# A change to a kernel

A Trainium2 kernel in raw Bass. Each change is traced through the code before it is run; then its result is given, and at the end why.

## The inputs

From the reference program:

~~~python
D_MODEL = 1024
BATCH = 1
SEQ = 256
DEPTH = 1
LRU_WIDTH = 512
LRU_BLOCKS = 8
LRU_BD = LRU_WIDTH // LRU_BLOCKS
LRU_C = 8.0
CONV_W = 4
DIFF_HEADS = 4
DIFF_HD = 64
DIFF_QBLK = 128
SWA_HEADS = 8
SWA_KV_HEADS = 2
SWA_GROUP = SWA_HEADS // SWA_KV_HEADS
SWA_HD = 64
WINDOW = 128
SWA_BLK = WINDOW
N_BRANCHES = 3
BRANCH_WIDTH = 512
REL_BUCKETS = 32
REL_MAX_DIST = 128
N_ATTN_HEADS = DIFF_HEADS + SWA_HEADS
N_EXPERTS = 32
TOP_K = 4
D_FF = 1024
SWIGLU_LIMIT = 7.0
SWIGLU_ALPHA = 1.702
MOE_BLK = 128
NORM_EPS = 1e-6
NEG_INF = -1e30
IN_SPLITS = (LRU_WIDTH, LRU_WIDTH,
             DIFF_HEADS * 2 * DIFF_HD, DIFF_HEADS * 2 * DIFF_HD, DIFF_HEADS * 2 * DIFF_HD,
             SWA_HEADS * SWA_HD, SWA_KV_HEADS * SWA_HD, SWA_KV_HEADS * SWA_HD,
             N_BRANCHES * D_MODEL)
IN_WIDTH = sum(IN_SPLITS)
MEM_LEN = 256
SSM_WIDTH = 512
SSM_GROUP = 16
SSM_GROUPS = SSM_WIDTH // SSM_GROUP
SSM_STATE = 64
DSA_HEADS = 8
DSA_HEAD_DIM = 64
IDX_HEADS = 4
IDX_DIM = 64
def setup_inputs(seed=0):
    out = dict(first_inputs(seed))
    for name, value in second_inputs(seed + 1).items():
        if name != "x":
            out[name + "_2"] = value
    return out
def setup_inputs(seed=0):
    import zlib
    import numpy as np
    out = dict(_drawn_inputs(seed))
    spreads = {}
    factors = {'norm_mix': 3.009,
     'lru_ba': 8.0,
     'lru_bx': 8.0,
     'diff_qnorm': 3.5,
     'diff_knorm': 8.0,
     'diff_subln': 3.221,
     'swa_qnorm': 6.079,
     'swa_knorm': 4.982,
     'swa_sinks': 5.72,
     'b1': 4.225,
     'b2': 5.015,
     'g_mem_2': 8.0,
     'lam_re_2': 200.0,
     'c_re_2': 175.616,
     'g_q_2': 30.292,
     'g_k_2': 28.281,
     'g_qm_2': 8.0,
     'g_km_2': 8.0,
     'b_expert_2': 34.092,
     'lam_im_2': 64.0,
     'log_dt_2': 64.0,
     'b_re_2': 64.0,
     'b_im_2': 64.0,
     'c_im_2': 64.0,
     'w_glu_2': 4.536,
     'g_ffn_2': 6.79,
     'b_group_2': 8.0}
    for name, (base, spread) in spreads.items():
        noise = np.random.default_rng([zlib.crc32(name.encode()), seed]).standard_normal(out[name].shape)
        drawn = base * np.exp(spread * noise) if base else spread * noise
        out[name] = jnp.asarray(drawn.astype(out[name].dtype))
    for name, factor in factors.items():
        out[name] = (out[name] * factor).astype(out[name].dtype)
    return out
~~~

## The kernel

This version passes the check below. Parts that the changes do not touch are left out, as marked.

~~~python
import math
from contextlib import ExitStack
import numpy as np
import concourse.bass as bass
from concourse import mybir
ALU = mybir.AluOpType
ACT = mybir.ActivationFunctionType
F32 = mybir.dt.float32
I32 = mybir.dt.int32
AX = mybir.AxisListType.X
NSLOT = 7
SLOT = 4096
NEG = -1.0e30
LOW = -3.0e38
NE = 32
# ... lines 16 to 21 left out
ALL = (0, 1, 2, 3, 4, 5, 6, 7)
# ... lines 23 to 44 left out
        self.e, self.sem, self.n, self.met = e, sem, 0, {}
    def wait_ge(self, sem, value):
        if self.met.get(id(sem), 0) < value:
            self.e.wait_ge(sem, value)
            self.met[id(sem)] = value
# ... lines 50 to 57 left out
    def mark(self):
        return (self.sem, self.n)
def bc(ap, axis, shape):
    return ap.unsqueeze(axis).to_broadcast(shape)
def kpn(w):
    return w.rearrange("(k p) n -> p k n", p=128)
# ... lines 64 to 72 left out
def build(nc, a, out, ctx):
    sem = lambda name: ctx.enter_context(nc.semaphore(name))
    s_pe, s_act, s_dve, s_pool = (sem(n) for n in ("s_pe", "s_act", "s_dve", "s_pool"))
# ... lines 76 to 78 left out
        sem(n) for n in ("s_rt", "s_b1", "s_b2", "s_pos", "s_ssm", "s_bc", "s_r2", "s_out"))
# ... lines 80 to 85 left out
    psum = ctx.enter_context(nc.psum_tensor("ps", [128, 4096], F32))
    banks = [psum[:, 512 * i:512 * i + 512] for i in range(8)]
    gd = nc.dram_tensor("bias_rows", (12, 384), F32).ap()
    pe, act, dve, pool, got, wts, slot, bank = (Marks(0) for _ in range(8))
    read = Marks((s_pe, 0))
    tables = (pe, act, dve, pool, got, wts, slot, bank, read)
    def A(off, *shape, part=None):
        n = int(np.prod(shape))
        return cut(ar[:, off:off + n] if part is None else ar[part[0]:part[1], off:off + n], shape)
    def RG_(i, off, *shape):
        n = int(np.prod(shape))
        return cut(ring[:, i * SLOT + off:i * SLOT + off + n], shape)
    def ps(*name):
        return banks[bank[name if len(name) > 1 else name[0]]]
# ... lines 100 to 104 left out
    XV, XNV, YV = A(X, 2, 1024), A(XN, 2, 1024), A(Y, 2, 1024)
    HV = A(HT, 8, 256)
    GM, GF = A(GMo, 1024), A(GFo, 1024)
    KMT, VM = A(KMTo, 4, 256), A(VMo, 2, 512)
    ident, j8, ones, iota, upper = (A(CST + 128 * i, 128) for i in range(5))
    VC = A(VCo, 128)
    CMB, RK, CO_, CNI = A(COL, 2, 32), A(COL + 64, 2, 32), A(COL + 128, 2, 32), A(COL + 192, 32)
# ... lines 112 to 120 left out
    A1, A2, cc, sp, spt, halfb = cols(8), cols(8), cols(8), cols(4), cols(4), cols(8)
# ... lines 122 to 126 left out
    FLG = [small[:, 100 + 2 * i:102 + 2 * i] for i in range(2)]
    rows, row_at = {}, [0]
# ... lines 129 to 141 left out
        rows[name] = row_at[0]
# ... lines 143 to 165 left out
    MEMT = A(Y, 8, 256)
# ... lines 167 to 183 stand in the diff
# ... lines 184 to 188 left out
    TAB = ring[:, 4 * SLOT:6 * SLOT].rearrange("p (j f n) -> p j f n", j=16, f=2)
# ... lines 190 to 202 left out
    MSK, RL, VAL, SCO = A(GMo + 960, 2, 256), A(8192, 4, 256), A(GMo + 1472, 256), A(GMo + 1728, 256)
    KD, KID = A(GMo + 1472, 2, 128), A(GMo + 1728, 2, 128)
    NJ = A(7168, 2048)
    W36, B36 = A(9216, 8, 36), A(9504, 36)
# ... lines 207 to 212 left out
    HALF = lambda h: slice(512 * h, 512 * h + 512)
    TB = lambda tb: slice(128 * tb, 128 * tb + 128)
    def fetcher(q, sems, done, tag=()):
        held, turn, count = [None] * NSLOT, {}, [0] * NSLOT
        def fetch(name, src, *shape, lane):
            k = turn.get(lane, 0)
            turn[lane] = k + 1
            i = lane[k % len(lane)]
            if held[i] is not None:
                q.wait_ge(done, pe[("free",) + held[i]])
            q.e.dma_start(RG_(i, 0, *shape), src).then_inc(sems[i], 16)
            count[i] += 16
            held[i] = tag + name
            slot[tag + name], wts[tag + name] = i, count[i]
        return fetch
    def sync(q):
        fetch = fetcher(q, s_w, s_pe)
# ... lines 230 to 237 left out
        for name, c0, n in (("xr", 0, 512), ("gr", 512, 512), ("dq", 1024, 512), ("dk", 1536, 512),
                            ("dv", 2048, 512), ("sq", 2560, 512), ("skv", 3072, 256)):
# ... lines 240 to 245 left out
        for h in range(2):
            fetch(("wo", 1, h), kpn(a["w_out"][0])[:, :, HALF(h)], 8, 512, lane=d1)
# ... lines 248 to 259 stand in the diff
            fetch((name,), w_in2[:, :, c0:c0 + n], 8, n, lane=d2)
# ... lines 261 to 263 left out
        for n in (2, 1, 0):
            for h in range(2):
                fetch(("up", n, h), kpn((a["w_up_ssm_2"], a["w_up_dsa_2"], a["w_up_mem_2"])[n][0])[:, :, HALF(h)],
                      4, 512, lane=d2)
# ... lines 268 to 279 stand in the diff
            q.e.dma_start(out[0, 128 * tb:128 * tb + 128, :], XV[:, tb, :]).then_inc(s_out, 16)
        q.wait_ge(s_out, 32)
    class Tensor:
        def __init__(self, t, sems, tag=()):
            self.t, self.sems, self.tag, self.held, self.turn = t, sems, tag, {}, {}
        def claim(self, *name, lane=ALL):
            name = name if len(name) > 1 else name[0]
            k = self.turn.get(lane, 0)
            self.turn[lane] = k + 1
            i = lane[k % len(lane)]
            if i in self.held:
                self.t.wait_ge(*read[self.held[i]])
            self.held[i] = name
            bank[name] = i
            return banks[i]
        def weights(self, *name):
            name = self.tag + name
            self.t.wait_ge(self.sems[slot[name]], wts[name])
            return slot[name]
        def free(self, *name):
            pe[("free",) + self.tag + name] = self.t.n
        def sums(self, o, pairs):
# ... lines 302 to 312 stand in the diff
        tensor_start(t, w)
# ... lines 314 to 319 left out
    def tensor_start(t, w):
# ... lines 321 to 328 left out
        def ada(p, h):
            i = w.weights("ada", p, h)
            W = RG_(i, 0, 8, 512)
# ... lines 332 to 384 left out
    def tensor_features(t, w, name, src=None):
        for k in range(8):
            b = w.claim(name, k)
            for tb in range(2):
                ins = t.e.transpose(b[:, TB(tb)], (XNV if src is None else src)[:, tb, TB(k)], ident)
            pe[name, k] = t(ins)
    def proj_f(t, w, name):
        W = RG_(w.weights(name), 0, 8, 512)
# ... lines 393 to 397 left out
        W = RG_(w.weights(name), 0, 8, n)
        for tb in range(2):
# ... lines 400 to 403 left out
        c, tb, half = i // 4, i // 2 % 2, i % 2
        if half == 0:
            w.claim("gate", blk, c, tb, lane=FILL)
        W = RG_(w.weights("gate", blk, c), 0, 8, 512)
# ... lines 408 to 495 left out
    def tensor_merge(t, w, blk, name, srcs, order):
        for n in order:
            t.wait_ge(s_dve, dve["branch", blk, n])
            for h in range(2):
                W = RG_(w.weights(name, n, h), 0, 4, 512)
# ... lines 501 to 507 left out
    def tensor_out(t, w, blk):
# ... lines 509 to 511 left out
        W = [RG_(w.weights("wo", blk, h), 0, 8, 512) for h in range(2)]
        for tb in range(2):
            for h in range(2):
                b = w.claim("wo", blk, tb, h)
                pe["wo", blk, tb, h] = w.sums(b[:, :], [(MT[:, k, TB(tb)], W[h][:, k, :]) for k in range(8)])
# ... lines 517 to 522 stand in the diff
        for tb in range(2):
            pe["rt", m, tb] = w.sums(b[:, 64 * tb:64 * tb + n], [(HV[:, k, TB(tb)], W[:, k, :]) for k in range(8)])
        for k in range(0, 8, 2):
# ... lines 526 to 532 stand in the diff
        w.sums(b[:, 0:32], [(upper, SEL[:, 0, :])])
        w.sums(b[:, 32:64], [(upper, SEL[:, 1, :]), (ones, SEL[:, 0, :])])
        pe["rk", m] = w.sums(b[:, 64:96], [(ones, SEL[:, 0, :]), (ones, SEL[:, 1, :])])
# ... lines 536 to 543 stand in the diff
            b = w.claim("hg", m, u, h, lane=lane)
            for k in range(4):
                pe["hg", m, u, h, k] = w.sums(b[:, TB(k)], [(XNV[:, tb, TB(4 * h + k)], SB[u % 2][:, tb, :])
# ... lines 547 to 556 stand in the diff
        tensor_features(t, w, "h2")
# ... lines 558 to 561 left out
        for tb in range(2):
# ... lines 563 to 566 left out
        for tb in range(2):
# ... lines 568 to 571 left out
        t.wait_ge(s_dve, dve["flag", 1])
# ... lines 573 to 629 stand in the diff
        tensor_features(t, w, "h3")
# ... lines 631 to 639 left out
        for i in range(2):
# ... lines 641 to 646 left out
            t.wait_ge(s_bc, got["bc"])
# ... lines 648 to 729 left out
        t.wait_ge(s_act, act["yg"])
        W = RG_(w.weights("glu"), 0, 4, 512)
# ... lines 732 to 737 left out
    def tensor_moe2(t, w):
        e = t.e
# ... lines 740 to 778 stand in the diff
    class Region:
        def __init__(self, q, m, sem_):
# ... lines 781 to 783 left out
            flag = FLG[m - 1][0:1, 0:1].bitcast(I32)
            q.wait_ge(s_dve, dve["flag", m])
# ... lines 786 to 790 left out
        def __exit__(self, *exc):
            if exc[0] is None:
                p_pe, p_act, p_dve, _ = past_sems[self.m - 1]
# ... lines 794 to 796 left out
    def sync_past1(q):
        p_pe, p_act, p_dve, p_w = past_sems[0]
# ... lines 799 to 806 left out
    def sync_past2(q):
        p_pe, p_act, p_dve, p_w = past_sems[1]
        with Region(q, 2, None) as r:
            fetch = fetcher(r, p_w, p_pe, ("past2",))
# ... lines 811 to 815 left out
    def down(t, w, m, x, nk, name):
        for h in range(2):
            W = RG_(w.weights(name, x, h), 0, nk, 512)
# ... lines 819 to 822 left out
    def tensor_past1(t):
        pe["end", 1] = t.n
# ... lines 825 to 831 stand in the diff
                for s in range(4):
                    W = RG_(w.weights("w1", x, s), 0, 8, 512)
                    for f in range(2):
                        b = w.claim("p1", x, 2 * s + f)
                        for par in range(2):
                            c0 = 256 * f + par
# ... lines 838 to 843 left out
                r.wait_ge(p_dve, dve["pa", 1, x])
                down(r, w, 1, x, 8, "w2")
            pe["past", 1] = r.n
    def tensor_past2(t):
        pe["end", 2] = t.n
        p_pe, p_act, p_dve, p_w = past_sems[1]
        with Region(t, 2, p_pe) as r:
            w = Tensor(r, p_w, ("past2",))
            for x in range(NE):
                for f in range(4):
                    W = [RG_(w.weights(nm, x), 0, 8, 512) for nm in ("w_gate_2", "w_up_2")]
# ... lines 855 to 860 left out
                r.wait_ge(p_dve, dve["pa", 2, x])
# ... lines 862 to 872 left out
    def vector_past1(q):
# ... lines 874 to 879 stand in the diff
                read["ph", k] = v.mark()
            dve["ph"] = n
            for x in range(NE):
                for f in range(8):
                    glu, lin, sg = TMP[f % 2]
# ... lines 885 to 897 left out
    def vector_past2(q):
        dve["end", 2] = q.n
        p_pe, p_act, p_dve, p_w = past_sems[1]
# ... lines 901 to 915 left out
    def scalar_past1(q):
        act["end", 1] = q.n
        p_pe, p_act, p_dve, p_w = past_sems[0]
        with Region(q, 1, p_act) as s:
            for x in range(NE):
                for f in range(8):
                    s.wait_ge(p_dve, dve["pglu", x, f])
# ... lines 923 to 926 left out
        p_pe, p_act, p_dve, p_w = past_sems[1]
# ... lines 928 to 944 left out
        for tb in range(2):
# ... lines 946 to 950 left out
        for tb in range(2):
# ... lines 952 to 963 left out
    def turned_v(v, name, dst, n, gain, after=None):
# ... lines 965 to 981 left out
        v(v.own.scalar_tensor_tensor(out=cc, in0=cc, scalar=1.0, in1=vcol("c", 0, 8), op0=ALU.add, op1=ALU.mult))
# ... lines 983 to 1033 left out
        for A_, nm, p in ((A1, "norm_mix", 0), (A2, "norm_ffn", 1)):
# ... lines 1035 to 1077 left out
        v(v.own.scalar_tensor_tensor(out=XR, in0=XR, scalar=1.0, in1=bc(sp, 2, [128, 4, 256]),
                                     op0=ALU.add, op1=ALU.mult))
        dve["rg"] = v.n
        v(v.own.scalar_tensor_tensor(out=XC, in0=IG, scalar=1.0, in1=XC, op0=ALU.add, op1=ALU.mult))
        v.wait_ge(s_act, act["aa"])
        v(v.own.tensor_tensor(IG, AA, AA, ALU.mult))
        dve["mult"] = v(v.own.scalar_tensor_tensor(out=XR, in0=IG, scalar=1.0, in1=XR, op0=ALU.add, op1=ALU.mult))
# ... lines 1085 to 1155 left out
        for tb in range(2):
# ... lines 1157 to 1179 left out
    def vector_ranks(v, m, cap):
        v(v.own.tensor_scalar(SEL, CMB, 0.0, None, ALU.not_equal))
        dve["sel", m] = v.n
        v.wait_ge(s_pe, pe["rk", m])
        b = ps("rk", m)
        rk = b[:, 0:64].rearrange("p (b n) -> p b n", b=2)
        v(v.own.tensor_scalar(CO_, rk, float(cap), None, ALU.is_ge))
        v(v.own.tensor_tensor(CO_, CO_, CMB, ALU.mult))
        v(v.own.scalar_tensor_tensor(out=RK, in0=rk, scalar=1.0, in1=SEL, op0=ALU.add, op1=ALU.mult))
        v(v.own.tensor_scalar(RK, RK, -1.0, None, ALU.add))
        if m == 1:
            v(v.own.tensor_copy(CNI.bitcast(I32), b[:, 64:96]))
        F = FLG[m - 1]
        v(v.own.tensor_reduce(F[:, 0:1], b[:, 64:96], AX, ALU.max))
# ... lines 1194 to 1218 stand in the diff
        v(v.own.reciprocal(rx, ssx))
        dve["xn2"] = scaled_rows(v, XNV, XV, rx)
# ... lines 1221 to 1227 left out
        for tb in range(2):
            v(v.own.max(TOP[:, tb, :], E[:, tb, :]))
        dve["nm", 1] = v(v.own.tensor_scalar(NM, TOP[:, :, 0], -1.0, None, ALU.mult))
        v(v.own.memset(TOP[:, :, 4:8], LOW))
        for tb in range(2):
# ... lines 1233 to 1235 left out
        v(v.own.tensor_tensor(CMB, CMB, E2[:, :, 0:32], ALU.mult))
        v(v.own.tensor_reduce(SM, CMB, AX, ALU.add))
# ... lines 1238 to 1244 stand in the diff
        for tb in range(2):
            for h in range(2):
                v.wait_ge(s_pe, pe["y0", tb, h])
# ... lines 1248 to 1275 stand in the diff
        v(v.own.tensor_scalar(k, k, MAGIC, None, ALU.add))
# ... lines 1277 to 1280 left out
    def vector_dense2(v):
        for tb in range(2):
# ... lines 1283 to 1305 left out
        own = KD
        v(v.own.tensor_tensor(own, PR.rearrange("p (b q) -> p b q", b=2), bc(ident, 1, [128, 2, 128]), ALU.mult))
        v(v.own.tensor_reduce(POS, own, AX, ALU.add))
        for tb in range(2):
# ... lines 1310 to 1360 left out
        w1, w2 = (NJ[:, 896 * i:896 * i + 896].rearrange("p (b h w) -> p b h w", b=2, w=32) for i in range(2))
# ... lines 1362 to 1430 left out
        for c in range(4):
# ... lines 1432 to 1447 left out
            C, S = TAB[:, js, 0, :], TAB[:, js, 1, :]
# ... lines 1449 to 1460 left out
        for tb in range(2):
# ... lines 1462 to 1466 left out
    def vector_moe2(v):
# ... lines 1468 to 1480 left out
        for tb in range(2):
            v(v.own.max(T8[:, tb, :], E16[:, tb, :]))
        dve["nm", 2] = v(v.own.tensor_scalar(NM, T8[:, :, 0], -1.0, None, ALU.mult))
        v(v.own.memset(T8[:, :, 1:8], LOW))
        for tb in range(2):
# ... lines 1486 to 1492 left out
        for tb in range(2):
            v(v.own.max(T8[:, tb, :], E40[:, tb, :]))
        v.wait_ge(s_act, act["gg"])
        dve["nm", 3] = v(v.own.tensor_scalar(NM, T8[:, :, 0], -1.0, None, ALU.mult))
        v(v.own.reciprocal(GG, GS2))
        v(v.own.memset(T8[:, :, 2:8], LOW))
        for tb in range(2):
# ... lines 1500 to 1503 left out
        v(v.own.tensor_reduce(GS2, EX, AX, ALU.add))
# ... lines 1505 to 1529 stand in the diff
        scalar_moe1(s)
# ... lines 1531 to 1538 left out
        for tb in range(2):
            n = s(s.own.activation(junk[:, tb, :], src[:, tb, :], ACT.Square, accum_out=ss[:, tb:tb + 1]))
        act["sq", name] = n
    def scalar_start(s):
# ... lines 1543 to 1554 left out
        for name, src, n in vecs:
            width = 64 if name in ("dqn", "dkn", "sqn", "skn") else 128
            for o in range(0, 128, width):
                e.dma_start(VR[rows[name]:rows[name] + n, o:o + width], src).then_inc(s_vr, 16)
# ... lines 1559 to 1562 left out
        for W, nm in ((WA, "lru_wa"), (WX, "lru_wx")):
            for hf in range(2):
                r = slice(64 * hf, 64 * hf + 64)
                e.dma_start(W[r, :, r], a[nm][0].rearrange("(c h) i j -> h i c j", h=2)[hf]).then_inc(s_wa, 16)
# ... lines 1567 to 1570 left out
        e.dma_start(WR1, kpn(a["w_router"][0])).then_inc(s_rt, 16)
# ... lines 1572 to 1579 left out
        s(s.own.activation(spt, spt, ACT.Exp, scale=-1.0))
# ... lines 1581 to 1598 left out
        for tb in range(2):
# ... lines 1600 to 1604 left out
        c, tb = g // 2, g % 2
# ... lines 1606 to 1634 left out
    def scalar_dense1(s):
# ... lines 1636 to 1655 left out
        for tb in range(2):
# ... lines 1657 to 1681 left out
        for tb in range(2):
# ... lines 1683 to 1691 left out
            k += 16
# ... lines 1693 to 1708 stand in the diff
            if u > 1:
                s.wait_ge(s_pe, l1(u - 2))
# ... lines 1711 to 1714 left out
    def scalar_moe1(s):
        scalar_again(s, 1)
        s.e.dma_start(B1R, a["b1"][0]).then_inc(s_b1, 16)
        s.wait_ge(s_dve, dve["nm", 1])
# ... lines 1719 to 1753 stand in the diff
            s.wait_ge(s_dve, dve["x2", tb])
            n = s(s.own.activation(XNV[:, tb, :], XV[:, tb, :], ACT.Square, accum_out=ssx[:, tb:tb + 1]))
# ... lines 1756 to 1765 left out
        for C, nm in ((CR, "c_re_2"), (CI, "c_im_2")):
# ... lines 1767 to 1792 left out
        for tb in range(2):
# ... lines 1794 to 1832 left out
        e.dma_start(W36[:, :, 0:4], kpn(a["w_group_2"][0])).then_inc(s_r2, 16)
        e.dma_start(W36[:, :, 4:36], kpn(a["w_expert_2"][0])).then_inc(s_r2, 16)
# ... lines 1835 to 1842 left out
        for f in range(4):
            s.wait_ge(s_pe, pe["glu", f])
            n = s(s.own.activation(SGT[:, f, :], ps("glu", f)[:, 0:256], ACT.Sigmoid))
# ... lines 1846 to 1848 left out
        for tb in range(2):
# ... lines 1850 to 1853 left out
    def scalar_moe2(s):
        scalar_again(s, 2)
        s.wait_ge(s_dve, dve["nm", 2])
        for tb in range(2):
# ... lines 1858 to 1860 left out
        s.wait_ge(s_dve, dve["nm", 3])
        for tb in range(2):
            n = s(s.own.activation(EX[:, tb, :], E40[:, tb, 0:32], ACT.Exp, bias=NM[:, tb:tb + 1]))
# ... lines 1864 to 1875 stand in the diff
                s.wait_ge(s_pe, pe["l2_2", u - 2, 1])
            act["at2", u] = s(s.own.activation(ATB[u % 2][:, 0:4, :],
# ... lines 1878 to 1887 stand in the diff
# ... lines 1888 to 1896 left out
        while n < 256:
            c0, s0, c1, s1 = (TAB[:, :, f, k:k + 1] for k in (n - 1, 1) for f in range(2))
# ... lines 1899 to 1921 left out
    block = ctx.enter_context(nc.Block())
# ... lines 1923 to 1978 left out
~~~

## The check

Each version is built for the chip and then run in the instruction-level simulator with its race detector on. The run must end, and the outputs must be finite and agree with the reference within bounds. A version can fail by a data race, a semaphore race, a deadlock, NaN or inf, wrong values, a read of memory that it has not written, or a refusal by the build. The simulator fills memory that was never written with NaN and refuses most reads of bytes that still belong to an earlier tile.

## Change 1, to the kernel above

~~~diff
--- before.py
+++ after.py
@@ -167,17 +167,19 @@
     OTMP = [A(HT + 512 * i, 512) for i in range(2)]
     HGB = [A(1024 * i, 8, 128) for i in range(2)]
     ATB = [A(2048 + 1024 * i, 8, 128) for i in range(2)]
-    ACB, YGB = A(4096, 4, 256), A(5120, 1024)
-    SB = [A(6144 + 256 * i, 2, 128) for i in range(2)]
-    SWB = A(6656, 2, 128)
-    SWT = [A(6912 + 256 * i, 256) for i in range(2)]
-    TM = [A(7424 + 768 * i, 768) for i in range(2)]
+    ACB, YG_ = A(4096, 4, 256), [A(5120 + 1024 * i, 1024) for i in range(2)]
+    SB = [A(7168 + 256 * i, 2, 128) for i in range(2)]
+    SWB = A(7680, 2, 2, 128)
+    SWT = [A(8192 + 512 * i, 2, 256) for i in range(2)]
+    TM = [A(9216 + 768 * i, 768) for i in range(2)]
+    AC2 = A(4096, 512)
     B1R = A(HT, 2048, part=(0, 32))
     L, E, E2 = A(10000, 2, 32), A(10064, 2, 40), A(10144, 2, 40)
     TOP, NM, SM = A(10224, 2, 8), A(10240, 2), A(10242, 2)
     CT, SEL = A(10256, 256, part=(0, 32)), A(10512, 2, 32)
     AT = [A(2048 * i, 8, 256) for i in range(2)]
     TMP = [[A(4096 + 768 * i + 256 * j, 256) for j in range(3)] for i in range(2)]
+    PROW = A(8192, 2, 1024)
     B1P = A(6144, 2048, part=(0, 32))
     OD2, OM, OSS, QMT = A(6144, 4, 256), A(7168, 4, 256), A(8192, 4, 256), A(9216, 4, 256)
     PT_TMP = 6144
@@ -248,12 +250,13 @@
         q.wait_ge(s_pe, pe["br", 1, 1, 1])
         q.wait_ge(s_dve, dve["od"])
         for u in range(NE):
-            w1, w2 = kpn(a["w1"][0, u]), kpn(a["w2"][0, u])
-            for j in range(2):
-                for h in range(2):
-                    fetch(("w1", u, j, h), w1[:, :, HALF(2 * h + j)], 8, 512, lane=(0, 1, 2, 3, 4, 5, 6))
-            for h in range(2):
-                fetch(("w2", u, h), w2[:, :, HALF(h)], 8, 512, lane=(0, 1, 2, 3, 4, 5, 6))
+            w1, w2 = a["w1"][0, u], a["w2"][0, u]
+            for c in range(4):
+                fetch(("w1", u, c), w1[256 * c:256 * c + 256, :].rearrange("(p r) n -> p r n", r=2), 2, 2048,
+                      lane=ALL[:7])
+            for g in range(2):
+                fetch(("w2", u, g), w2[512 * g:512 * g + 512, :].rearrange("(s p r) n -> p s r n", s=2, r=2),
+                      2, 2, 1024, lane=ALL[:7])
         sync_past1(q)
         d2 = (0, 1, 2)
         for name, c0, n in (("u", 0, 512), ("q2", 512, 512), ("kqi", 1024, 452), ("qm", 1476, 512)):
@@ -268,12 +271,11 @@
         for h in range(2):
             fetch(("wo", 2, h), kpn(a["w_out_2"][0])[:, :, HALF(h)], 8, 512, lane=d2)
         q.wait_ge(s_pe, pe["up", 0, 1, 1])
-        for u in range(NE // 2):
-            for nm in ("w_gate_2", "w_up_2"):
-                for i in range(2):
-                    fetch((nm, u, i), kpn(a[nm][0, 2 * u + i]), 8, 512, lane=(3, 4, 5, 6, 0, 1, 2))
-            for i in range(2):
-                fetch(("w_down_2", u, i), kpn(a["w_down_2"][0, 2 * u + i]), 4, 1024, lane=(3, 4, 5, 6, 0, 1, 2))
+        for u in range(NE // 4):
+            for nm, r in (("w_gate_2", 8), ("w_up_2", 8), ("w_down_2", 4)):
+                for i in range(4):
+                    fetch((nm, u, i), a[nm][0, 4 * u + i].rearrange("(p r) n -> p r n", r=r), r, SLOT // r,
+                          lane=(3, 4, 5, 6, 0, 1, 2))
         sync_past2(q)
         for tb in range(2):
             q.wait_ge(s_dve, dve["out", tb])
@@ -302,11 +304,10 @@
             for i, (l, r) in enumerate(pairs):
                 ins = self.t.e.matmul(o, l, r, start=(i == 0), stop=(i == len(pairs) - 1))
             return self.t(ins)
-        def halves(self, outs, pairs):
-            n = len(pairs[0])
-            for i in range(n):
-                for h in range(2):
-                    ins = self.t.e.matmul(outs[h], pairs[h][i][0], pairs[h][i][1], start=(i == 0), stop=(i == n - 1))
+        def quarters(self, b, steps):
+            for k, four in enumerate(steps):
+                for i, (l, r) in enumerate(four):
+                    ins = self.t.e.matmul(b[32 * i:32 * i + 32, :], l, r, start=(k == 0), stop=(k == len(steps) - 1))
             return ins
     def tensor(t):
         w = Tensor(t, s_w)
@@ -517,6 +518,16 @@
                 if tb == 1:
                     w.free("wo", blk, h)
     TL1, TL2, HL, YL = (4, 5, 6), (3, 4, 5), (0, 1, 2), (6, 7)
+    flag = lambda u: CNI.bitcast(I32)[0:1, u:u + 1]
+    def either(q, u, limit, body):
+        n, met = q.n, dict(q.met)
+        count = q.e.value_load(flag(u))
+        with q.e.If(count > limit):
+            body()
+        q.met = met
+        with q.e.Else():
+            q.e.wait_ge(q.sem, n)
+            q.e.nop().then_inc(q.sem, q.n - n)
     def tensor_route(t, w, m, W, n, cap):
         b = w.claim("rt", m)
         t.wait_ge((s_rt, s_r2)[m - 1], got["rt", m])
@@ -526,7 +537,7 @@
             b = w.claim("rows", m, k)
             for i in range(2):
                 for tb in range(2):
-                    ins = t.e.transpose(b[:, TB(2 * i + tb)], HV[:, k + i, TB(tb)], ident)
+                    ins = t.e.transpose(b[:, TB(2 * tb + i)], HV[:, k + i, TB(tb)], ident)
             pe["rows", m, k] = t(ins)
         t.wait_ge(s_dve, dve["sel", m])
         b = w.claim("rk", m)
@@ -536,8 +547,9 @@
     def gather(t, w, m, u, lane):
         b = w.claim("swt", m, u, lane=lane)
         t.wait_ge(s_dve, dve["sel", m, u])
-        for tb in range(2):
-            ins = t.e.transpose(b[:, TB(tb)], SWB[:, tb, :], ident)
+        for i in range(2 if m == 1 else 1):
+            for tb in range(2):
+                ins = t.e.transpose(b[:, TB(2 * i + tb)], SWB[:, i, tb, :], ident)
         pe["swt", m, u] = t(ins)
         t.wait_ge(s_act, act["rows", m])
         for h in range(2):
@@ -547,10 +559,14 @@
                                                            for tb in range(2)])
     def spread(t, w, m, u, lane):
         t.wait_ge(s_act, act["yg", m, u])
-        for tb in range(2):
-            for h in range(2):
-                b = w.claim("sp", m, u, tb, h, lane=lane)
-                pe["sp", m, u, tb, h] = w.sums(b[:, :], [(SWT[u % 2][:, TB(tb)], YGB[:, HALF(h)])])
+        def block(i):
+            for tb in range(2):
+                for h in range(2):
+                    b = w.claim("sp", m, u, i, tb, h, lane=lane)
+                    pe["sp", m, u, i, tb, h] = w.sums(b[:, :], [(SWT[u % 2][:, i, TB(tb)], YG_[i][:, HALF(h)])])
+        block(0)
+        if m == 1:
+            either(t, u, 64, lambda: block(1))
     def tensor_moe1(t, w):
         e = t.e
         t.wait_ge(s_dve, dve["xn2"])
@@ -573,57 +589,71 @@
         t.wait_ge(s_b1, 16)
         gather(t, w, 1, 0, TL1)
         for u in range(NE):
-            flag = CNI.bitcast(I32)[0:1, u:u + 1]
             HG, AT_ = HGB[u % 2], ATB[u % 2]
-            pick = ident[0:32, u:u + 1].to_broadcast([32, 64])
+            pick = ident[0:32, u:u + 1].to_broadcast([32, 32])
             t.wait_ge(s_act, act["hg", 1, u])
-            for j in range(2):
-                W = [RG_(w.weights("w1", u, j, h), 0, 8, 512) for h in range(2)]
-                for blk in range(2):
-                    b = w.claim("l1", u, j, blk, lane=(2 * j + blk,))
-                    terms = lambda: w.halves([b[64 * h:64 * h + 64, :] for h in range(2)],
-                                             [[(pick, B1R[:, HALF(2 * h + j)])] +
-                                              [(HG[:, k, 64 * blk:64 * blk + 64], W[h][:, k, :]) for k in range(8)]
-                                              for h in range(2)])
-                    if blk == 0:
-                        pe["l1", u, j, 0] = t(terms())
-                    else:
-                        pe["l1", u, j, 1] = tensor_wide(t, flag, terms)
-                for h in range(2):
-                    w.free("w1", u, j, h)
-            def turn_act(j):
-                t.wait_ge(s_dve, dve["ac", u, j, 1])
-                b = w.claim("at", u, j, lane=TL1)
-                for blk in range(2):
-                    for i in range(2):
-                        ins = e.transpose(b[:, TB(2 * blk + i)], ACB[:, 2 * j + blk, TB(i)], ident)
-                pe["at", u, j] = t(ins)
-            turn_act(0)
+            def layer1(b, n, arrive):
+                W = []
+                steps = [[(pick, B1R[:, HALF(s)]) for s in range(4)]]
+                for c in range(4):
+                    W.append(RG_(slot["w1", u, c], 0, 2, 2048))
+                    steps += [[(HG[:, 2 * c + r, 32 * n:32 * n + 32], W[c][:, r, HALF(s)]) for s in range(4)]
+                              for r in range(2)]
+                for k, four in enumerate(steps):
+                    if arrive and k % 2:
+                        w.weights("w1", u, k // 2)
+                    for s, (l, r) in enumerate(four):
+                        ins = e.matmul(b[32 * s:32 * s + 32, :], l, r, start=(k == 0), stop=(k == 8))
+                return ins
+            def layer2(b, n, arrive):
+                for s in range(4):
+                    if arrive and s % 2 == 0:
+                        w.weights("w2", u, s // 2)
+                    W = RG_(slot["w2", u, s // 2], 0, 2, 2, 1024)
+                    for h in range(2):
+                        for r in range(2):
+                            ins = e.matmul(b[64 * h + 32 * r:64 * h + 32 * r + 32, :],
+                                           AT_[:, 2 * s + r, 32 * n:32 * n + 32], W[:, s % 2, r, HALF(h)],
+                                           start=(s == 0), stop=(s == 3))
+                return ins
+            def more(layer, b):
+                count = e.value_load(flag(u))
+                with e.If(count > 32):
+                    with e.If(count > 64):
+                        layer(b[1], 2, False)
+                        with e.If(count > 96):
+                            layer(b[2], 3, False)
+                    layer(b[0], 1, False).then_inc(s_pe, 1)
+                with e.Else():
+                    e.wait_ge(s_pe, t.n)
+                    e.nop().then_inc(s_pe, 1)
+                t.n += 1
+                return t.n
+            pe["l1", u, 0] = t(layer1(w.claim("l1", u, 0, lane=(0,)), 0, True))
+            pe["l1x", u] = more(layer1, [w.claim("l1", u, n, lane=(n,)) for n in (1, 2, 3)])
+            for c in range(4):
+                w.free("w1", u, c)
             if u > 0:
                 spread(t, w, 1, u - 1, TL1)
-            turn_act(1)
+            def turn_act(k, passes):
+                b = w.claim("at", u, k, lane=TL1)
+                t.wait_ge(s_dve, dve["ac", u, passes[-1]])
+                for i, n in enumerate(passes):
+                    for r in range(2):
+                        ins = e.transpose(b[:, TB(2 * i + r)], ACB[:, n, TB(r)], ident)
+                pe["at", u, k] = t(ins)
+            turn_act(0, (0,))
             if u + 1 < NE:
                 gather(t, w, 1, u + 1, TL1)
-            W = [RG_(w.weights("w2", u, h), 0, 8, 512) for h in range(2)]
-            t.wait_ge(s_act, act["at", u, 1])
-            for blk in range(2):
-                b = w.claim("l2", u, blk, lane=(7,) if blk == 0 else (3,))
-                terms = lambda: w.halves([b[64 * h:64 * h + 64, :] for h in range(2)],
-                                         [[(AT_[:, k, 64 * blk:64 * blk + 64], W[h][:, k, :]) for k in range(8)]
-                                          for h in range(2)])
-                pe["l2", u, blk] = t(terms()) if blk == 0 else tensor_wide(t, flag, terms)
-            for h in range(2):
-                w.free("w2", u, h)
+            turn_act(1, (1,))
+            turn_act(2, (2, 3))
+            t.wait_ge(s_act, act["at", u, 0])
+            pe["l2", u, 0] = t(layer2(w.claim("l2", u, 0, lane=(7,)), 0, True))
+            t.wait_ge(s_act, act["at", u, 2])
+            pe["l2x", u] = more(layer2, [w.claim("l2", u, n, lane=(n,)) for n in (1, 2, 3)])
+            for g in range(2):
+                w.free("w2", u, g)
         spread(t, w, 1, NE - 1, TL1)
-    def tensor_wide(t, flag, terms):
-        count = t.e.value_load(flag)
-        with t.e.If(count > 64):
-            terms().then_inc(s_pe, 1)
-        with t.e.Else():
-            t.e.wait_ge(s_pe, t.n)
-            t.e.nop().then_inc(s_pe, 1)
-        t.n += 1
-        return t.n
     def tensor_dense2(t, w):
         e = t.e
         t.wait_ge(s_dve, dve["xn3"])
@@ -740,39 +770,37 @@
         t.wait_ge(s_dve, dve["xn4"])
         tensor_features(t, w, "h4")
         t.wait_ge(s_dve, dve["h4"])
-        tensor_route(t, w, 2, W36, 36, 64)
+        tensor_route(t, w, 2, W36, 36, 32)
         gather(t, w, 2, 0, TL2)
-        for u in range(NE // 2):
+        for u in range(NE // 4):
             HG, AT_ = HGB[u % 2], ATB[u % 2]
+            rows = [slice(32 * i, 32 * i + 32) for i in range(4)]
             t.wait_ge(s_act, act["hg", 2, u])
             for nm in ("w_gate_2", "w_up_2"):
-                W = [RG_(w.weights(nm, u, i), 0, 8, 512) for i in range(2)]
+                W = [RG_(w.weights(nm, u, i), 0, 8, 512) for i in range(4)]
                 b = w.claim(nm, u, lane=HL)
-                pe[nm, u] = t(w.halves([b[64 * i:64 * i + 64, :] for i in range(2)],
-                                       [[(HG[:, k, 64 * i:64 * i + 64], W[i][:, k, :]) for k in range(8)]
-                                        for i in range(2)]))
-                for i in range(2):
+                pe[nm, u] = t(w.quarters(b, [[(HG[:, r, rows[i]], W[i][:, r, :]) for i in range(4)]
+                                             for r in range(8)]))
+                for i in range(4):
                     w.free(nm, u, i)
             if u > 0:
                 spread(t, w, 2, u - 1, TL2)
-            if u + 1 < NE // 2:
+            if u + 1 < NE // 4:
                 gather(t, w, 2, u + 1, TL2)
             t.wait_ge(s_dve, dve["ac2", u])
             b = w.claim("at2", u, lane=TL2)
-            ac = ACB[:, 0:2, :].rearrange("p a b -> p (a b)")
-            for f in range(4):
-                ins = e.transpose(b[:, TB(f)], ac[:, TB(f)], ident)
+            for r in range(4):
+                ins = e.transpose(b[:, TB(r)], AC2[:, TB(r)], ident)
             pe["at2", u] = t(ins)
-            W = [RG_(w.weights("w_down_2", u, i), 0, 4, 1024) for i in range(2)]
+            W = [RG_(w.weights("w_down_2", u, i), 0, 4, 1024) for i in range(4)]
             t.wait_ge(s_act, act["at2", u])
             for h in range(2):
                 b = w.claim("l2_2", u, h, lane=YL)
-                pe["l2_2", u, h] = t(w.halves([b[64 * i:64 * i + 64, :] for i in range(2)],
-                                              [[(AT_[:, k, 64 * i:64 * i + 64], W[i][:, k, HALF(h)])
-                                                for k in range(4)] for i in range(2)]))
-            for i in range(2):
+                pe["l2_2", u, h] = t(w.quarters(b, [[(AT_[:, r, rows[i]], W[i][:, r, HALF(h)]) for i in range(4)]
+                                                    for r in range(4)]))
+            for i in range(4):
                 w.free("w_down_2", u, i)
-        spread(t, w, 2, NE // 2 - 1, TL2)
+        spread(t, w, 2, NE // 4 - 1, TL2)
     def settle(q, m):
         for s, table in ((s_pe, pe), (s_act, act), (s_dve, dve)):
             q.wait_ge(s, table["end", m])
@@ -825,7 +853,8 @@
         p_pe, p_act, p_dve, p_w = past_sems[0]
         with Region(t, 1, p_pe) as r:
             w = Tensor(r, p_w, ("past1",))
-            tensor_features(r, w, "ph")
+            r.wait_ge(p_dve, dve["prow"])
+            tensor_features(r, w, "ph", PROW)
             r.wait_ge(p_dve, dve["ph"])
             r.wait_ge(s_pb, 16)
             for x in range(NE):
@@ -874,6 +903,11 @@
         dve["end", 1] = q.n
         p_pe, p_act, p_dve, p_w = past_sems[0]
         with Region(q, 1, p_dve) as v:
+            for c in range(4):
+                o, i = (z[:, :, 256 * c:256 * c + 256] for z in (PROW, XNV))
+                n = v(v.own.tensor_copy(o.rearrange("p b (q r) -> p b q r", r=2),
+                                        i.rearrange("p b (r q) -> p b q r", r=2)))
+            dve["prow"] = n
             for k in range(8):
                 v.wait_ge(p_pe, pe["ph", k])
                 n = v(v.own.tensor_copy(HV[:, k, :], ps("ph", k)[:, 0:256]))
@@ -1194,25 +1228,38 @@
         read["rk", m] = v.mark()
         v(v.own.tensor_scalar(F[:, 1:2], F[:, 0:1], float(cap), None, ALU.is_gt))
         dve["flag", m] = v(v.own.tensor_copy(F[:, 0:1].bitcast(I32), F[:, 1:2]))
-    def vector_select(v, m, u, parts):
+    def vector_select(v, m, u):
         if u > 1:
             v.wait_ge(s_pe, pe["hg", m, u - 2, 1, 3])
         if u > 0:
             v.wait_ge(s_pe, pe["swt", m, u - 1])
-        for tb in range(2):
-            for x, c0, n in parts:
-                v(v.own.tensor_scalar(SB[u % 2][:, tb, c0:c0 + n], iota[:, 0:n], RK[:, tb, x:x + 1], None,
-                                      ALU.is_equal))
-                k = v(v.own.tensor_scalar(SWB[:, tb, c0:c0 + n], iota[:, 0:n], RK[:, tb, x:x + 1],
-                                          CMB[:, tb, x:x + 1], ALU.is_equal, ALU.mult))
+        if m == 1:
+            v(v.own.tensor_tensor(SB[u % 2], bc(iota, 1, [128, 2, 128]), RK[:, :, u:u + 1].to_broadcast([128, 2, 128]),
+                                  ALU.is_equal))
+            for i in range(2):
+                for tb in range(2):
+                    twice = bc(SB[u % 2][:, tb, 64 * i:64 * i + 64].rearrange("p (n s) -> p n s", n=2), 2,
+                               [128, 2, 2, 32])
+                    k = v(v.own.tensor_scalar(SWB[:, i, tb, :].rearrange("p (n d s) -> p n d s", n=2, d=2), twice,
+                                              CMB[:, tb, u:u + 1], None, ALU.mult))
+        else:
+            four = [z[:, :, 4 * u:4 * u + 4].unsqueeze(3).to_broadcast([128, 2, 4, 32]) for z in (RK, CMB)]
+            S = SB[u % 2].rearrange("p b (x s) -> p b x s", x=4)
+            v(v.own.tensor_tensor(S, iota[:, 0:32].unsqueeze(1).unsqueeze(1).to_broadcast([128, 2, 4, 32]), four[0],
+                                  ALU.is_equal))
+            k = v(v.own.tensor_tensor(SWB[:, 0].rearrange("p b (x s) -> p b x s", x=4), S, four[1], ALU.mult))
         dve["sel", m, u] = k
     def vector_spread(v, m, u):
-        for tb in range(2):
-            for h in range(2):
-                v.wait_ge(s_pe, pe["sp", m, u, tb, h])
-                o = YV[:, tb, HALF(h)]
-                v(v.own.tensor_tensor(o, ps("sp", m, u, tb, h)[:, :], o, ALU.add))
-                read["sp", m, u, tb, h] = v.mark()
+        def block(i):
+            for tb in range(2):
+                for h in range(2):
+                    v.wait_ge(s_pe, pe["sp", m, u, i, tb, h])
+                    o = YV[:, tb, HALF(h)]
+                    v(v.own.tensor_tensor(o, ps("sp", m, u, i, tb, h)[:, :], o, ALU.add))
+                    read["sp", m, u, i, tb, h] = v.mark()
+        block(0)
+        if m == 1:
+            either(v, u, 64, lambda: block(1))
     def vector_moe1(v):
         v.wait_ge(s_act, act["sq", "x1"])
         mean_root(v, ssx, 1024.0, "x1")
@@ -1238,7 +1285,7 @@
         v(v.own.reciprocal(SM, SM))
         dve["cmb", 1] = v(v.own.tensor_tensor(CMB, CMB, bc(SM, 2, [128, 2, 32]), ALU.mult))
         vector_ranks(v, 1, 128)
-        vector_select(v, 1, 0, [(0, 0, 128)])
+        vector_select(v, 1, 0)
         v.wait_ge(s_pe, pe["ct"])
         dve["ct"] = v(v.own.tensor_copy(CT, ps("ct")[0:32, 0:256]))
         read["ct"] = v.mark()
@@ -1248,28 +1295,29 @@
                 v(v.own.tensor_copy(YV[:, tb, HALF(h)], ps("y0", tb, h)[:, :]))
                 read["y0", tb, h] = v.mark()
         v.wait_ge(s_act, act["rows", 1])
-        for i in (1, 3):
+        for i in (1, 2, 3):
             dve_n = v(v.own.memset(banks[i][:, :], 0.0))
         dve["banks"] = dve_n
         for u in range(NE):
-            for j in range(2):
-                for blk in range(2):
-                    M = TM[blk]
-                    glu, lin, sg = (M[:, 256 * i:256 * i + 256] for i in range(3))
-                    b = ps("l1", u, j, blk)
-                    v.wait_ge(s_pe, pe["l1", u, j, blk])
-                    dve["glu", u, j, blk] = v(v.own.tensor_scalar(glu, b[:, 0:512:2], 7.0, None, ALU.min))
-                    v(v.own.tensor_scalar(lin, b[:, 1:512:2], 7.0, -7.0, ALU.min, ALU.max))
-                    read["l1", u, j, blk] = v.mark()
-                    v(v.own.scalar_tensor_tensor(out=lin, in0=lin, scalar=1.0, in1=glu, op0=ALU.add, op1=ALU.mult))
-                    v.wait_ge(s_act, act["sg", u, j, blk])
-                    if u > 0:
-                        v.wait_ge(s_pe, pe["at", u - 1, j])
-                    dve["ac", u, j, blk] = v(v.own.tensor_tensor(ACB[:, 2 * j + blk, :], lin, sg, ALU.mult))
-            if u > 0:
-                vector_spread(v, 1, u - 1)
-            if u + 1 < NE:
-                vector_select(v, 1, u + 1, [(u + 1, 0, 128)])
+            for n in range(4):
+                M = TM[n % 2]
+                glu, lin, sg = (M[:, 256 * i:256 * i + 256] for i in range(3))
+                b = ps("l1", u, n)
+                v.wait_ge(s_pe, pe["l1", u, 0] if n == 0 else pe["l1x", u])
+                dve["glu", u, n] = v(v.own.tensor_scalar(glu, b[:, 0:512:2], 7.0, None, ALU.min))
+                v(v.own.tensor_scalar(lin, b[:, 1:512:2], 7.0, -7.0, ALU.min, ALU.max))
+                read["l1", u, n] = v.mark()
+                v(v.own.scalar_tensor_tensor(out=lin, in0=lin, scalar=1.0, in1=glu, op0=ALU.add, op1=ALU.mult))
+                v.wait_ge(s_act, act["sg", u, n])
+                if u > 0:
+                    v.wait_ge(s_pe, pe["at", u - 1, (0, 1, 2, 2)[n]])
+                o = ACB[:, n, :].rearrange("p (r q) -> p q r", r=2)
+                dve["ac", u, n] = v(v.own.tensor_tensor(o, lin.rearrange("p (q r) -> p q r", r=2),
+                                                        sg.rearrange("p (q r) -> p q r", r=2), ALU.mult))
+                if n == 0 and u > 0:
+                    vector_spread(v, 1, u - 1)
+                if n == 0 and u + 1 < NE:
+                    vector_select(v, 1, u + 1)
         vector_spread(v, 1, NE - 1)
     def vector_angles(v, ang, k):
         v(v.own.tensor_scalar(k, ang, 1.0 / TWO_PI, None, ALU.mult))
@@ -1505,25 +1553,26 @@
         v(v.own.reciprocal(GS2, GS2))
         v(v.own.tensor_tensor(GS2, GS2, GG, ALU.mult))
         dve["cmb", 2] = v(v.own.tensor_tensor(CMB, EX, bc(GS2, 2, [128, 2, 32]), ALU.mult))
-        vector_ranks(v, 2, 64)
-        parts = lambda u: [(2 * u, 0, 64), (2 * u + 1, 64, 64)]
-        vector_select(v, 2, 0, parts(0))
+        vector_ranks(v, 2, 32)
+        vector_select(v, 2, 0)
         v(v.own.memset(YV, 0.0))
-        for u in range(NE // 2):
-            sg, ac = TM[0][:, 0:512], ACB[:, 0:2, :].rearrange("p a b -> p (a b)")
+        for u in range(NE // 4):
+            sg = TM[0][:, 0:512]
             v.wait_ge(s_act, act["sg2", u])
             v(v.own.tensor_tensor(sg, ps("w_gate_2", u)[:, :], sg, ALU.mult))
             read["w_gate_2", u] = v.mark()
+            if u + 1 < NE // 4:
+                vector_select(v, 2, u + 1)
             v.wait_ge(s_pe, pe["w_up_2", u])
             if u > 0:
                 v.wait_ge(s_pe, pe["at2", u - 1])
-            dve["ac2", u] = v(v.own.tensor_tensor(ac, ps("w_up_2", u)[:, :], sg, ALU.mult))
+            dve["ac2", u] = v(v.own.tensor_tensor(
+                AC2.rearrange("p (r q) -> p q r", r=4), ps("w_up_2", u).rearrange("p (q r) -> p q r", r=4),
+                sg.rearrange("p (q r) -> p q r", r=4), ALU.mult))
             read["w_up_2", u] = v.mark()
             if u > 0:
                 vector_spread(v, 2, u - 1)
-            if u + 1 < NE // 2:
-                vector_select(v, 2, u + 1, parts(u + 1))
-        vector_spread(v, 2, NE // 2 - 1)
+        vector_spread(v, 2, NE // 4 - 1)
     def scalar(s):
         scalar_start(s)
         scalar_dense1(s)
@@ -1693,16 +1742,23 @@
         got["pos"] = k
     def scalar_again(s, m):
         for k in range(0, 8, 2):
+            b = ps("rows", m, k)
             s.wait_ge(s_pe, pe["rows", m, k])
-            n = s(s.own.activation(XNV[:, :, TB(k).start:TB(k).start + 256].rearrange("p b (i d) -> p i b d", i=2),
-                                   ps("rows", m, k)[:, :].rearrange("p (i b d) -> p i b d", i=2, b=2), ACT.Copy))
+            if m == 1:
+                o = XNV[:, :, 128 * k:128 * k + 256].rearrange("p b (r q) -> p b q r", r=2)
+                n = s(s.own.activation(o, b.rearrange("p (b q r) -> p b q r", b=2, r=2), ACT.Copy))
+            else:
+                o = XNV.rearrange("p b (r q) -> p b q r", r=8)[:, :, 16 * k:16 * k + 32, :]
+                n = s(s.own.activation(o, b.rearrange("p (b q r) -> p b q r", b=2, r=8), ACT.Copy))
             read["rows", m, k] = s.mark()
         act["rows", m] = n
     def scalar_gather(s, m, u, l1):
         s.wait_ge(s_pe, pe["swt", m, u])
+        n = 3 - m
         if u > 1:
-            s.wait_ge(s_pe, pe["sp", m, u - 2, 1, 1])
-        s(s.own.activation(SWT[u % 2], ps("swt", m, u)[:, 0:256], ACT.Copy))
+            s.wait_ge(s_pe, pe["sp", m, u - 2, n - 1, 1, 1])
+        s(s.own.activation(SWT[u % 2][:, 0:n, :], ps("swt", m, u)[:, 0:256 * n].rearrange("p (i q) -> p i q", i=n),
+                           ACT.Copy))
         read["swt", m, u] = s.mark()
         for h in range(2):
             s.wait_ge(s_pe, pe["hg", m, u, h, 3])
@@ -1719,35 +1775,38 @@
         for tb in range(2):
             n = s(s.own.activation(CMB[:, tb, :], E[:, tb, 0:32], ACT.Exp, bias=NM[:, tb:tb + 1]))
         act["cmb", 1] = n
-        l1 = lambda u: pe["l1", u, 1, 1]
+        l1 = lambda u: pe["l1x", u]
         scalar_gather(s, 1, 0, l1)
         for u in range(NE):
-            for j in range(2):
-                for blk in range(2):
-                    s.wait_ge(s_dve, dve["glu", u, j, blk])
-                    act["sg", u, j, blk] = s(s.own.activation(TM[blk][:, 512:768], TM[blk][:, 0:256], ACT.Sigmoid,
-                                                              scale=1.702))
-            for j in range(2):
-                s.wait_ge(s_pe, pe["at", u, j])
-                if u > 1:
-                    s.wait_ge(s_pe, pe["l2", u - 2, 1])
-                for blk in range(2):
-                    o = ATB[u % 2].rearrange("p (h j i) s -> p j i h s", h=2, j=2)[:, j, :, :, 64 * blk:64 * blk + 64]
-                    n = s(s.own.activation(o, ps("at", u, j)[:, 256 * blk:256 * blk + 256].rearrange(
-                        "p (i h s) -> p i h s", i=2, h=2), ACT.Copy))
-                read["at", u, j] = s.mark()
-                act["at", u, j] = n
+            for n in range(4):
+                M = TM[n % 2]
+                s.wait_ge(s_dve, dve["glu", u, n])
+                act["sg", u, n] = s(s.own.activation(M[:, 512:768], M[:, 0:256], ACT.Sigmoid, scale=1.702))
+                if n == 0:
+                    turned_act(s, u, 0, (0,))
             if u + 1 < NE:
                 scalar_gather(s, 1, u + 1, l1)
+            turned_act(s, u, 1, (1,))
+            turned_act(s, u, 2, (2, 3))
             if u > 0:
-                s.wait_ge(s_pe, pe["sp", 1, u - 1, 1, 1])
-            for blk in range(2):
-                s.wait_ge(s_pe, pe["l2", u, blk])
+                s.wait_ge(s_pe, pe["sp", 1, u - 1, 1, 1, 1])
+            for n in range(4):
+                s.wait_ge(s_pe, pe["l2", u, 0] if n == 0 else pe["l2x", u])
                 for h in range(2):
-                    n = s(s.own.activation(YGB[64 * blk:64 * blk + 64, HALF(h)],
-                                           ps("l2", u, blk)[64 * h:64 * h + 64, :], ACT.Copy))
-                read["l2", u, blk] = s.mark()
-            act["yg", 1, u] = n
+                    k = s(s.own.activation(YG_[n // 2][64 * (n % 2):64 * (n % 2) + 64, HALF(h)],
+                                           ps("l2", u, n)[64 * h:64 * h + 64, :], ACT.Copy))
+                read["l2", u, n] = s.mark()
+            act["yg", 1, u] = k
+    def turned_act(s, u, k, passes):
+        s.wait_ge(s_pe, pe["at", u, k])
+        if u > 1:
+            s.wait_ge(s_pe, pe["l2x", u - 2])
+        for i, n in enumerate(passes):
+            o = ATB[u % 2].rearrange("p (s r) n -> p r s n", s=4)[:, :, :, 32 * n:32 * n + 32]
+            m = s(s.own.activation(o, ps("at", u, k)[:, 256 * i:256 * i + 256].rearrange(
+                "p (r s n) -> p r s n", r=2, s=4), ACT.Copy))
+        read["at", u, k] = s.mark()
+        act["at", u, k] = m
     def scalar_dense2(s):
         e = s.e
         for tb in range(2):
@@ -1864,12 +1923,12 @@
         act["ex"] = n
         l1 = lambda u: pe["w_up_2", u]
         scalar_gather(s, 2, 0, l1)
-        for u in range(NE // 2):
+        for u in range(NE // 4):
             s.wait_ge(s_pe, pe["w_gate_2", u])
             if u > 0:
                 s.wait_ge(s_dve, dve["ac2", u - 1])
             act["sg2", u] = s(s.own.activation(TM[0][:, 0:512], ps("w_gate_2", u)[:, :], ACT.Sigmoid))
-            if u + 1 < NE // 2:
+            if u + 1 < NE // 4:
                 scalar_gather(s, 2, u + 1, l1)
             s.wait_ge(s_pe, pe["at2", u])
             if u > 1:
@@ -1878,10 +1937,10 @@
                                                ps("at2", u)[:, :].rearrange("p (f s) -> p f s", f=4), ACT.Copy))
             read["at2", u] = s.mark()
             if u > 0:
-                s.wait_ge(s_pe, pe["sp", 2, u - 1, 1, 1])
+                s.wait_ge(s_pe, pe["sp", 2, u - 1, 0, 1, 1])
             for h in range(2):
                 s.wait_ge(s_pe, pe["l2_2", u, h])
-                n = s(s.own.activation(YGB[:, HALF(h)], ps("l2_2", u, h)[:, :], ACT.Copy))
+                n = s(s.own.activation(YG_[0][:, HALF(h)], ps("l2_2", u, h)[:, :], ACT.Copy))
                 read["l2_2", u, h] = s.mark()
             act["yg", 2, u] = n
     def gpsimd(g):
~~~

### Trace

**Step 1. Hunks in order.**
- Layout: YG_ 5120–7168, SB 7168–7680, SWB 7680–8192, SWT 8192–9216, TM 9216–10752, AC2 4096–4608, PROW 8192–10240.
- `sync`: w1 in four chunks, w2 in two, `w_*_2` four experts at a time; each fills one 4096-column slot.
- `quarters` replaces `halves`, with 32-partition outputs.
- `either` is new: a conditional on CNI that keeps semaphore counts equal.
- `tensor_route`, `gather`, `spread`: permuted row transposes, two selection blocks for m=1, conditional block 1.
- `tensor_moe1`: four 32-row passes, banks 0 to 3 and 7, `more` with nested Ifs.
- `tensor_moe2`: eight trips of four experts, cap 32.
- past1: PROW restores the order of XNV.
- Vector: select, spread, bank memset, four-pass loop, AC2.
- Scalar: permuted copies, `turned_act`, YG_.

**Step 2. Layout.** TM[1] is 9984–10752, over L, E, E2, TOP, NM, SM, CT (10256–10512) and SEL (10512–10576). Are any still live at its first write? That write is `glu` for u=0, n=1. The vector queue has by then waited for `pe["rk", m]` (SEL's reader) and `pe["y0", tb, h]` (after the CT product), and CMB has been formed from the exponentials of E. All are dead. SWT[0] is first written after `pe["swt", 1, 0]`; gather stands after the y0 loop on the tensor queue, and the Trainium skill's TensorE page says matmuls complete in program order, so y0's operands are also dead. SB and SWB are written before y0, at 7168–8192; offsets of hidden buffers (the b2 rows, for one) are left out and are not guessed at.

**Step 3. Weight order, m=1.** `scalar_again` puts feature 256c+2q+r at column 256c+128r+q. Transposed block 2c+r has partition q, and w1's `(p r) n` holds row 256c+2p+r at [p, r]. They match. The rows bank is now written at `TB(2 * tb + i)`, which is what `(b q r)` reads. The layer-1 output has partition 32s+row and hidden column j=2q+r; ACB stores it at 128r+q. The transposes land at block 2i+r, and `turned_act` writes ATB[q, 2s+r, 32n+row]. w2 slot g holds row 512g+256s'+2p+r, and `W[:, s % 2, r]` with s=2g+s' matches.

**Step 4. Does layer 2 lose half its sum?** The r halves go to separate partitions, `64 * h + 32 * r`. YG_ row 64(n%2)+32r+row holds a partial sum. SWB is built `(n d s)` with d=2 from the same 32 slots, so spread's contraction adds both partials. Correct. Each 32-partition output has `start` once, at s=0, in its own quadrant; the Trainium skill's PSUM page gives the zero region as bank × written quadrants, so interleaved groups do not clear each other. Layer 1 has start at k=0 and stop at 8; `steps` has 1+8 entries.

**Step 5. Arrivals and slots.** The odd k are 1, 3, 5, 7, waiting for chunks 0 to 3 before steps (1,2), (3,4), (5,6), (7,8). The conditional passes follow an unconditional pass that waited for all four. For w2, s=0 and s=2 wait for g=0 and 1. One m=1 trip needs six of seven slots and frees in fetch order. For m=2, twelve fetches per trip go over seven slots: the fourth `w_up_2` waits for the first gate's slot, freed after the gate product, which needs only the gates. No cycle.

**Step 6. `more`.** With count 20, Else waits `s_pe >= t.n`, then adds 1. With 50, pass 1 runs; with 70, passes 2 then 1; with 100, passes 2, 3, 1. Only pass 1's last matmul increments, and it is last in order. The bank claims are made in the argument list, outside the If, so their waits always execute. CNI was written before `dve["sel", 1, 0]`, awaited by gather.

**Step 7. Claims inside `either`.** Could a skipped claim lose the wait for a bank's previous reader? TL1 claims: gather 0–2, u=0 takes 3–8. In trip 1, spread block 0 takes 9–12 (banks 4, 5, 6, 4), block 1 takes 13–16 (5, 6, 4, 5). The previous holders for 13, 14, 15 are claims 10, 11, 12, all block-0 tiles read by vector. The next claim, 17 on bank 6, waits for claim 14's vector mark, larger than every block-0 mark; vector's Else first waits for its own n, then adds 4. Any four block-0 claims cover all three banks, so a middle trip and the last behave alike. `met` is restored, so a wait taken only in the body is not remembered as met.

**Step 8. Waits across engines, trip u.** Vector: pass 0, spread u−1, select u+1, passes 1–3. Tensor: l1, l1x, spread u−1, at 0, gather u+1, at 1, at 2, l2, l2x. Scalar: sg 0, at 0, sg 1–3, gather u+1, at 1, at 2, l2 copies. Spread needs `yg` of u−1 from the former scalar trip. At 0 needs pass 0 and vector's spread reads, both available. hg h1 at claim 20 takes bank 6 from at 0, which scalar has copied. At 1 at claim 21 takes bank 4 from swt, copied at the start of scalar's gather. No cycle appears.

**Step 9. Reuse.** ACB waits `pe["at", u - 1, (0, 1, 2, 2)[n]]`; ATB waits `l2x` of u−2; HG waits l1x of two experts before; SWB waits the previous swt; YG_ waits the last spread product of u−1, whose Else also follows block 0. TM's sigmoid n follows glu n, itself after product n−2.

**Step 10. Unwritten reads.** Vector and scalar always read banks 1–3, even when passes are skipped. The memset is now `(1, 2, 3)`, and those banks then hold only l1 or l2 data, so stale rows are finite; their selection columns are zero, and block 1 is skipped with count ≤ 64. When it runs, scalar has written all of YG_[1] through n=2, 3. Tensor's wait on `dve["banks"]` is not printed; the mark is of the last of the three memsets, so any wait on it covers bank 2.

**Step 11. m=2.** Feature 8q+r goes to column 128r+q: `16 * k:16 * k + 32` is right for k=0, 2, 4, 6. Gate rows are 8p+r. AC2 splits f=4q+r, and w_down row 4p+r matches. Slots are 32 per expert, cap 32, iota[0:32]; larger ranks match nothing and go to CO_. Select u+1 now precedes `ac2`, needing only hg u−1 and swt u, both issued earlier. Spread's fourth claim waits for vector's first spread read, which follows ac2 u, needing only gate and up. Operands are 32-partition outputs at 0, 32, 64, 96, legal column tiles.

**Step 12. past1.** PROW inverts the (r q) order into (q r). It lies above B1P, which ends at 8192, and above TMP. Tensor waits `dve["prow"]` before transposing. The entry into the region is left out; `settle` gives waits on the ends of tensor, scalar and vector.

**Step 13. Weighing.** No printed line yields a fault. The riskiest access is the conditional block-1 claim, closed by block 0 covering banks 4, 5 and 6 and by `q.e.nop().then_inc(q.sem, q.n - n)`. The remaining risk is a hidden buffer under the enlarged layout. The forecast is a pass.

Verdict before the run: it passes the check (chance of passing: 80 in 100).

### Result

The version passed the check. It also gave the right result on a Trainium2 chip.

## Why change 1 passed

A near version deadlocked:

~~~text
DeadlockException: Deadlock detected!
simulate(): machine quiescent with 9 timeline(s) still parked — deadlock:
  Core 0: DVE waits for ACT, ACT waits for PE, PE waits for DVE.
  The program has branches, so an instruction said to be still to come may never run.
  Core 0: DVE is stuck at I-23672 (EventSemaphore, just before kernel.py:1308): s_act (Sem101) is 158 and must be >= 160. ACT I-31715 (Activation, kernel.py:1799) would add 1, but comes 1 instruction after I-31714, where ACT is stuck; 757 more instructions would add to it.
[cut]
~~~

From that version to this one:

~~~diff
--- before.py
+++ after.py
@@ -180,4 +180,5 @@
     AT = [A(2048 * i, 8, 256) for i in range(2)]
     TMP = [[A(4096 + 768 * i + 256 * j, 256) for j in range(3)] for i in range(2)]
+    PROW = A(8192, 2, 1024)
     B1P = A(6144, 2048, part=(0, 32))
     OD2, OM, OSS, QMT = A(6144, 4, 256), A(7168, 4, 256), A(8192, 4, 256), A(9216, 4, 256)
@@ -853,5 +854,6 @@
         with Region(t, 1, p_pe) as r:
             w = Tensor(r, p_w, ("past1",))
-            tensor_features(r, w, "ph")
+            r.wait_ge(p_dve, dve["prow"])
+            tensor_features(r, w, "ph", PROW)
             r.wait_ge(p_dve, dve["ph"])
             r.wait_ge(s_pb, 16)
@@ -902,4 +904,9 @@
         p_pe, p_act, p_dve, p_w = past_sems[0]
         with Region(q, 1, p_dve) as v:
+            for c in range(4):
+                o, i = (z[:, :, 256 * c:256 * c + 256] for z in (PROW, XNV))
+                n = v(v.own.tensor_copy(o.rearrange("p b (q r) -> p b q r", r=2),
+                                        i.rearrange("p b (r q) -> p b q r", r=2)))
+            dve["prow"] = n
             for k in range(8):
                 v.wait_ge(p_pe, pe["ph", k])
@@ -1308,8 +1315,8 @@
                 dve["ac", u, n] = v(v.own.tensor_tensor(o, lin.rearrange("p (q r) -> p q r", r=2),
                                                         sg.rearrange("p (q r) -> p q r", r=2), ALU.mult))
+                if n == 0 and u > 0:
+                    vector_spread(v, 1, u - 1)
                 if n == 0 and u + 1 < NE:
                     vector_select(v, 1, u + 1)
-            if u > 0:
-                vector_spread(v, 1, u - 1)
         vector_spread(v, 1, NE - 1)
     def vector_angles(v, ang, k):
~~~

The easiest place to break is the four-pass loop in `vector_moe1`. For trips after the first, `tensor_moe1` issues `spread(t, w, 1, u - 1, TL1)` before `turn_act(0, (0,))`. Block 0 claims four tiles on the three banks of `TL1`. The fourth claim reuses the first tile's bank, so it waits for `vector_spread` to read that tile. Scalar runs `turned_act(s, u, 0, (0,))` before the sigmoids of passes 1 to 3, and vector's pass 1 waits for `act["sg", u, 1]`. Vector must therefore read the spread before pass 1, and `if n == 0 and u > 0:` puts `vector_spread(v, 1, u - 1)` there.

The near version called it after all four passes. Vector then waited for scalar's sigmoid, scalar for the `at` transposes, and tensor for a spread bank only vector could release. The message prints that cycle: DVE for ACT, ACT for PE, PE for DVE. DVE needs `s_act` 160 and finds 158. The two missing increments are likely the `turned_act` copy and the pass-1 sigmoid. The message does not name the trip. The rule comes from the code: engine program order plus the bank wait in `claim`. The PROW hunks are no part of this cycle.

The trace in hindsight. The forecast was right. Step 8 decided it: it puts "pass 0, spread u−1, select u+1, passes 1–3" in vector's order and finds that at 0 has what it needs. Recounting claims 17 to 21 gives banks 6, 4, 5, 6, 4, which agrees with the banks that steps 7 and 8 name. Step 13 ranked the conditional block-1 claim as riskiest, while the near run broke on block 0's fourth claim against vector's order; that is a ranking, and step 8 had already closed the point. Steps 2, 10 and 12 left doubts on hidden buffers, the unprinted wait on `dve["banks"]` and the region entry; the pass shows no fault from them in the simulator, and the chip gave the right result.

To carry over. When an in-order producer needs more tiles than its lane has banks, check that the consumer's reads come, in its own queue, before any wait that depends through other engines on work the producer issues later.
